# Start-up rework: input row norms split into two groups, with load order, transposes and hi/lo splits re-interleaved across the engines

A Trainium2 kernel in raw Bass, reviewed for correctness before it was run.

## The reference

~~~python
import math
import jax
import jax.numpy as jnp
from jax import lax
import numpy as np
D_MODEL = 1024
BATCH = 1
SEQ = 512
DEPTH = 1
DEC_BATCH = 1
DEC_SEQ = 256
PAST_LEN = 128
A_HEADS = 4
A_HD = 64
A_VD = 2 * A_HD
A_ROT = A_HD // 4
A_THETA = 500000.0
Q_BLOCK = 128
R_HEADS = 4
R_DK = 64
R_DV = 2 * R_DK
R_CHUNK = 128
R_THETA = 10000.0
N_GROUPS = 4
EXPERTS_PER_GROUP = 8
N_EXPERTS = N_GROUPS * EXPERTS_PER_GROUP
TOP_K = 2
D_EXPERT = 512
EXPERT_BLOCK = 256
EPS = 1e-6
A_QK_W = A_HEADS * 2 * A_HD
A_V_W = A_HEADS * A_VD
R_QK_W = R_HEADS * R_DK
R_V_W = R_HEADS * R_DV
IN_WIDTHS = (A_QK_W, A_QK_W, A_V_W, R_QK_W, R_QK_W, R_V_W, R_V_W, D_MODEL, D_MODEL)
D_IN = sum(IN_WIDTHS)
kernel_name = 'hybrid_diffattn_retention_hmoe'
def rmsnorm(x, g=None):
    xf = x.astype(jnp.float32)
    y = xf * lax.rsqrt(jnp.mean(xf * xf, axis=-1, keepdims=True) + EPS)
    if g is not None:
        y = y * g.astype(jnp.float32)
    return y.astype(x.dtype)
def partial_rotary(x, pos, rot_dim, theta):
    inv = theta ** (-jnp.arange(0, rot_dim, 2, dtype=jnp.float32) / rot_dim)
    ang = pos[:, None] * inv[None, :]
    cos = jnp.cos(ang)
    sin = jnp.sin(ang)
    xf = x.astype(jnp.float32)
    half = rot_dim // 2
    x1 = xf[..., :half]
    x2 = xf[..., half:rot_dim]
    out = jnp.concatenate([x1 * cos - x2 * sin, x2 * cos + x1 * sin, xf[..., rot_dim:]], axis=-1)
    return out.astype(x.dtype)
def diff_attention(q, k, v, lam, subln_g, lam_init):
    B, S = q.shape[0], q.shape[1]
    pos = jnp.arange(S, dtype=jnp.float32)
    q = partial_rotary(jnp.transpose(q, (0, 2, 3, 1, 4)), pos, A_ROT, A_THETA)
    k = partial_rotary(jnp.transpose(k, (0, 2, 3, 1, 4)), pos, A_ROT, A_THETA)
    v = jnp.transpose(v, (0, 2, 1, 3))
    nb = S // Q_BLOCK
    qb = jnp.moveaxis(q.reshape(B, A_HEADS, 2, nb, Q_BLOCK, A_HD), 3, 0)
    scale = A_HD ** -0.5
    def one_block(qblk):
        s = jnp.einsum('bhcqd,bhckd->bhcqk', qblk, k, preferred_element_type=jnp.float32) * scale
        p = jax.nn.softmax(s, axis=-1)
        a = p[:, :, 0] - lam * p[:, :, 1]
        return jnp.einsum('bhqk,bhkv->bhqv', a.astype(v.dtype), v)
    o = lax.map(one_block, qb)
    o = jnp.transpose(o, (1, 0, 3, 2, 4)).reshape(B, S, A_HEADS, A_VD)
    o = rmsnorm(o, subln_g) * (1.0 - lam_init)
    return o.reshape(B, S, A_V_W)
def _decay_scan(u, decay, reverse):
    def step(state, u_i):
        return decay * state + u_i, state
    _, states = lax.scan(step, jnp.zeros_like(u[:, :, 0]), jnp.moveaxis(u, 2, 0), reverse=reverse)
    return jnp.moveaxis(states, 0, 2)
def retention(q, k, v, decay_f, decay_b):
    B, S = q.shape[0], q.shape[1]
    C = R_CHUNK
    n = S // C
    f32 = jnp.float32
    pos = jnp.arange(S, dtype=f32)
    qf = partial_rotary(jnp.transpose(q, (0, 2, 1, 3)).astype(f32), pos, R_DK, R_THETA)
    kf = partial_rotary(jnp.transpose(k, (0, 2, 1, 3)).astype(f32), pos, R_DK, R_THETA) * (R_DK ** -0.5)
    vf = jnp.transpose(v, (0, 2, 1, 3)).astype(f32)
    qc = qf.reshape(B, R_HEADS, n, C, R_DK)
    kc = kf.reshape(B, R_HEADS, n, C, R_DK)
    vc = vf.reshape(B, R_HEADS, n, C, R_DV)
    lgf = -jnp.exp(decay_f.astype(f32))[:, None]
    lgb = -jnp.exp(decay_b.astype(f32))[:, None]
    idx = jnp.arange(C, dtype=f32)
    rel = idx[:, None] - idx[None, :]
    mask = (jnp.where(rel >= 0, jnp.exp(lgf[:, :, None] * jnp.maximum(rel, 0.0)), 0.0)
            + jnp.where(rel < 0, jnp.exp(lgb[:, :, None] * jnp.maximum(-rel, 0.0)), 0.0))
    s = jnp.einsum('bhncd,bhnmd->bhncm', qc, kc) * mask[None, :, None]
    y = jnp.einsum('bhncm,bhnmv->bhncv', s, vc)
    uf = jnp.einsum('bhncd,bhncv->bhndv', kc * jnp.exp(lgf * (C - 1 - idx))[None, :, None, :, None], vc)
    sf = _decay_scan(uf, jnp.exp(lgf * C)[:, :, None], reverse=False)
    y = y + jnp.einsum('bhncd,bhndv->bhncv', qc * jnp.exp(lgf * (idx + 1))[None, :, None, :, None], sf)
    ub = jnp.einsum('bhncd,bhncv->bhndv', kc * jnp.exp(lgb * idx)[None, :, None, :, None], vc)
    sb = _decay_scan(ub, jnp.exp(lgb * C)[:, :, None], reverse=True)
    y = y + jnp.einsum('bhncd,bhndv->bhncv', qc * jnp.exp(lgb * (C - idx))[None, :, None, :, None], sb)
    y = rmsnorm(y.reshape(B, R_HEADS, S, R_DV))
    return jnp.transpose(y, (0, 2, 1, 3)).reshape(B, S, R_V_W).astype(v.dtype)
def token_mixer(xn, w_in, lam_q1, lam_k1, lam_q2, lam_k2, subln_g, ret_decay_f, ret_decay_b,
                w_pa, w_pb, w_out, lam_init):
    B, S, _ = xn.shape
    f32 = jnp.float32
    z = jnp.einsum('bsd,de->bse', xn, w_in)
    qa, ka, va, qr, kr, vr, gr, ga, gb = jnp.split(z, np.cumsum(IN_WIDTHS)[:-1].tolist(), axis=-1)
    lam = (jnp.exp(jnp.sum(lam_q1.astype(f32) * lam_k1.astype(f32)))
           - jnp.exp(jnp.sum(lam_q2.astype(f32) * lam_k2.astype(f32))) + lam_init)
    oa = diff_attention(qa.reshape(B, S, A_HEADS, 2, A_HD), ka.reshape(B, S, A_HEADS, 2, A_HD),
                        va.reshape(B, S, A_HEADS, A_VD), lam, subln_g, lam_init)
    ob = retention(qr.reshape(B, S, R_HEADS, R_DK), kr.reshape(B, S, R_HEADS, R_DK),
                   vr.reshape(B, S, R_HEADS, R_DV), ret_decay_f, ret_decay_b)
    ob = jax.nn.silu(gr) * ob
    merged = jax.nn.sigmoid(ga) * (oa @ w_pa) + jax.nn.sigmoid(gb) * (ob @ w_pb)
    return merged @ w_out
def hier_moe(xn, w_rg, b_rg, w_re, b_re, w1, w3, w2):
    B, S, D = xn.shape
    f32 = jnp.float32
    xt = xn.reshape(-1, D)
    T = xt.shape[0]
    lg = jnp.einsum('td,dg->tg', xt, w_rg, preferred_element_type=f32) + b_rg.astype(f32)
    pg_top, g_sel = lax.top_k(jax.nn.softmax(lg, axis=-1), 1)
    le = jnp.einsum('td,gde->tge', xt, w_re, preferred_element_type=f32) + b_re.astype(f32)
    le = jnp.take_along_axis(le, g_sel[:, :, None], axis=1)[:, 0]
    pe_top, e_sel = lax.top_k(jax.nn.softmax(le, axis=-1), TOP_K)
    gate = pg_top * pe_top / jnp.sum(pe_top, axis=-1, keepdims=True)
    expert_id = (g_sel * EXPERTS_PER_GROUP + e_sel).reshape(-1)
    A = T * TOP_K
    tok = jnp.repeat(jnp.arange(T, dtype=jnp.int32), TOP_K)
    g_flat = gate.reshape(-1)
    order = jnp.argsort(expert_id)
    e_s = expert_id[order]
    tok_s = tok[order]
    g_s = g_flat[order]
    counts = jnp.bincount(expert_id, length=N_EXPERTS)
    start = jnp.cumsum(counts) - counts
    padded = (counts + EXPERT_BLOCK - 1) // EXPERT_BLOCK * EXPERT_BLOCK
    pend = jnp.cumsum(padded)
    pstart = pend - padded
    dest = pstart[e_s] + (jnp.arange(A, dtype=jnp.int32) - start[e_s])
    n_blocks = -(-A // EXPERT_BLOCK) + N_EXPERTS
    P = n_blocks * EXPERT_BLOCK
    slot_tok = jnp.zeros((P,), jnp.int32).at[dest].set(tok_s)
    slot_gate = jnp.zeros((P,), f32).at[dest].set(g_s)
    block_start = jnp.arange(n_blocks, dtype=pend.dtype) * EXPERT_BLOCK
    block_expert = jnp.minimum(jnp.searchsorted(pend, block_start, side='right'), N_EXPERTS - 1)
    def run_block(args):
        toks, gts, e = args
        xb = xt[toks]
        h = jax.nn.silu(xb @ w1[e]) * (xb @ w3[e])
        return (h @ w2[e]) * gts[:, None].astype(xt.dtype)
    yb = lax.map(run_block, (slot_tok.reshape(n_blocks, EXPERT_BLOCK),
                             slot_gate.reshape(n_blocks, EXPERT_BLOCK), block_expert))
    out = jnp.zeros_like(xt).at[slot_tok].add(yb.reshape(P, D))
    return out.reshape(B, S, D)
def trunk(x, attn_norm_g, w_in, lam_q1, lam_k1, lam_q2, lam_k2, subln_g, ret_decay_f, ret_decay_b,
          w_pa, w_pb, w_out, ffn_norm_g, w_rg, b_rg, w_re, b_re, w1, w3, w2, final_norm_g):
    for l in range(DEPTH):
        lam_init = 0.8 - 0.6 * math.exp(-0.3 * l)
        x = x + token_mixer(rmsnorm(x, attn_norm_g[l]), w_in[l], lam_q1[l], lam_k1[l], lam_q2[l],
                            lam_k2[l], subln_g[l], ret_decay_f[l], ret_decay_b[l], w_pa[l], w_pb[l],
                            w_out[l], lam_init)
        x = x + hier_moe(rmsnorm(x, ffn_norm_g[l]), w_rg[l], b_rg[l], w_re[l], b_re[l],
                         w1[l], w3[l], w2[l])
    return rmsnorm(x, final_norm_g)
def setup_inputs(seed: int = 0) -> dict:
    key = jax.random.key(seed)
    ks = jax.random.split(key, 24)
    f32 = jnp.float32
    def nrm(k, shape, scale):
        return jax.random.normal(k, shape, f32) * scale
    base_decay = jnp.log(-jnp.log1p(-(2.0 ** (-5.0 - jnp.arange(R_HEADS, dtype=f32)))))
    return {
        'x_prompt': nrm(ks[0], (BATCH, SEQ, D_MODEL), 1.0),
        'x_sample': nrm(ks[1], (DEC_BATCH, DEC_SEQ, D_MODEL), 1.0),
        'attn_norm_g': 1.0 + nrm(ks[2], (DEPTH, D_MODEL), 0.02),
        'w_in': nrm(ks[3], (DEPTH, D_MODEL, D_IN), D_MODEL ** -0.5),
        'lam_q1': nrm(ks[4], (DEPTH, A_HD), 0.1),
        'lam_k1': nrm(ks[5], (DEPTH, A_HD), 0.1),
        'lam_q2': nrm(ks[6], (DEPTH, A_HD), 0.1),
        'lam_k2': nrm(ks[7], (DEPTH, A_HD), 0.1),
        'subln_g': 1.0 + nrm(ks[8], (DEPTH, A_VD), 0.02),
        'ret_decay_f': base_decay[None, :] + nrm(ks[9], (DEPTH, R_HEADS), 0.05),
        'ret_decay_b': base_decay[None, :] + nrm(ks[10], (DEPTH, R_HEADS), 0.05),
        'w_pa': nrm(ks[11], (DEPTH, A_V_W, D_MODEL), A_V_W ** -0.5),
        'w_pb': nrm(ks[12], (DEPTH, R_V_W, D_MODEL), R_V_W ** -0.5),
        'w_out': nrm(ks[13], (DEPTH, D_MODEL, D_MODEL), D_MODEL ** -0.5),
        'ffn_norm_g': 1.0 + nrm(ks[14], (DEPTH, D_MODEL), 0.02),
        'w_rg': nrm(ks[15], (DEPTH, D_MODEL, N_GROUPS), D_MODEL ** -0.5),
        'b_rg': nrm(ks[16], (DEPTH, N_GROUPS), 0.01),
        'w_re': nrm(ks[17], (DEPTH, N_GROUPS, D_MODEL, EXPERTS_PER_GROUP), D_MODEL ** -0.5),
        'b_re': nrm(ks[18], (DEPTH, N_GROUPS, EXPERTS_PER_GROUP), 0.01),
        'w1': nrm(ks[19], (DEPTH, N_EXPERTS, D_MODEL, D_EXPERT), D_MODEL ** -0.5),
        'w3': nrm(ks[20], (DEPTH, N_EXPERTS, D_MODEL, D_EXPERT), D_MODEL ** -0.5),
        'w2': nrm(ks[21], (DEPTH, N_EXPERTS, D_EXPERT, D_MODEL), D_EXPERT ** -0.5),
        'final_norm_g': 1.0 + nrm(ks[22], (D_MODEL,), 0.02),
    }
def reference(x_prompt, x_sample, attn_norm_g, w_in, lam_q1, lam_k1, lam_q2, lam_k2, subln_g,
              ret_decay_f, ret_decay_b, w_pa, w_pb, w_out, ffn_norm_g, w_rg, b_rg, w_re, b_re,
              w1, w3, w2, final_norm_g):
    y_prompt = trunk(x_prompt, attn_norm_g, w_in, lam_q1, lam_k1, lam_q2, lam_k2, subln_g,
                     ret_decay_f, ret_decay_b, w_pa, w_pb, w_out, ffn_norm_g, w_rg, b_rg, w_re,
                     b_re, w1, w3, w2, final_norm_g)
    y_sample = trunk(x_sample, attn_norm_g, w_in, lam_q1, lam_k1, lam_q2, lam_k2, subln_g,
                     ret_decay_f, ret_decay_b, w_pa, w_pb, w_out, ffn_norm_g, w_rg, b_rg, w_re,
                     b_re, w1, w3, w2, final_norm_g)
    return (y_prompt, y_sample)
_drawn_inputs = setup_inputs
def setup_inputs(seed=0):
    import zlib
    import numpy as np
    out = dict(_drawn_inputs(seed))
    spreads = {}
    factors = {'subln_g': 2.948,
     'b_rg': 15.713,
     'b_re': 7.74,
     'final_norm_g': 22.544,
     'ffn_norm_g': 2.703}
    for name, (base, spread) in spreads.items():
        noise = np.random.default_rng([zlib.crc32(name.encode()), seed]).standard_normal(out[name].shape)
        drawn = base * np.exp(spread * noise) if base else spread * noise
        out[name] = jnp.asarray(drawn.astype(out[name].dtype))
    for name, factor in factors.items():
        out[name] = (out[name] * factor).astype(out[name].dtype)
    return out
~~~

## The kernel before

This version passed the check below.

Parts that the change does not touch are left out, as marked.

~~~python
from contextlib import ExitStack
import concourse.bass as bass
from concourse import mybir
F32 = mybir.dt.float32
F32R = mybir.dt.float32r
I32 = mybir.dt.int32
U32 = mybir.dt.uint32
ALU = mybir.AluOpType
ACT = mybir.ActivationFunctionType
AX = mybir.AxisListType
P = 128
D = 1024
KC = D // P
SEQS = (512, 256)
T = sum(SEQS)
NT = T // P
H = 4
HD = 64
VD = 128
D_IN = 5120
NCH = D_IN // 512
C_Q, C_V, C_R, C_VR, C_GR, C_GA, C_GB = 0, 1024, 1536, 2048, 2560, 3072, 4096
NG, EPG = 4, 8
NE = NG * EPG
FF = 512
CAP = 128
MAXB = T // CAP
NOV = (2 * T) // (CAP + 1)
NB = NE + NOV
QR = CAP // 4
EPS = 1e-6
LAM_INIT = 0.8 - 0.6
KB = 1024
RELW = 7 * P
PIECE = 2048
RAWS = 6
HLS = 4
ZP = 2 * NCH
PP = 8
PRE = ZP + PP
P_HI = (3, 0, 1, 2)
P_LO = (0, 1, 2, 3)
# ... lines 43 to 49 left out
NCST = _n
def constants():
# ... lines 52 to 57 left out
    put("ident", np.eye(P))
    put("tri", (i[:, None] < i[None, :]).astype(np.float32))
    put("ones", 1.0)
    put("rel", np.arange(RELW)[None, :] - 3 * P - i[:, None])
    for rot, theta, cn, sn in ((16, 500000.0, "cosA", "sinA"), (64, 10000.0, "cosR", "sinR")):
        inv = np.float32(theta) ** (-np.arange(0, rot, 2, dtype=np.float32) / np.float32(rot))
        inv = inv.astype(np.float32)
        ang = (np.arange(512, dtype=np.float32)[:, None] * inv[None, :]).astype(np.float32)
        for f, n in ((np.cos, cn), (np.sin, sn)):
            v = f(ang.astype(np.float64)).astype(np.float32).reshape(4, P, rot // 2)
# ... lines 68 to 74 left out
    put("quart", QR * np.arange(1, 4))
    put("tok", i[:, None] + P * np.arange(NT)[None, :])
    return t
def hybrid_layer(nc, A):
    ctx = ExitStack()
    base = (nc.sbuf_base + 63) // 64 * 64
    RAW_O, HL_O, D_O, E_O = 0, 48 * KB, 112 * KB, 160 * KB
# ... lines 82 to 85 left out
    wlo = [at(f"wlo{s}", HL_O + (HLS + s) * 8 * KB, [P, PIECE], F32R) for s in range(HLS)]
    xTh = at("xTh", D_O, [P, KC, T], F32R)
    xTl = at("xTl", D_O + 24 * KB, [P, KC, T], F32R)
    oTh = [at(f"oTh{b}", D_O + b * 12 * KB, [P, H, T], F32R) for b in range(2)]
    oTl = [at(f"oTl{b}", D_O + (2 + b) * 12 * KB, [P, H, T], F32R) for b in range(2)]
# ... lines 91 to 93 left out
    CST_O = E_O
    cst = at("cst", CST_O, [P, NCST])
    W_O = CST_O + (NCST * 4 + 63) // 64 * 64
# ... lines 97 to 104 left out
    gn1 = small("gn1", [P, KC])
    ssq = small("ssq", [P, 32])
    rstd = small("rstd", [P, 32])
    rs_a = small("rs_a", [P, 32])
    gsub = small("gsub", [P, 1])
    lamv = small("lamv", [P, 4])
    decay = small("decay", [P, 8])
    mx = small("mx", [P, 2, 2])
    nm = small("nm", [P, 2, 2])
    sume = small("sume", [P, 2, 2])
    rc = small("rc", [P, 2, 2])
    gates = small("gates", [P, 2, NT])
    slotf = small("slotf", [P, 2, NT])
    sloti = small("sloti", [P, 2, NT], U32)
    idxt = small("idxt", [P, NB + 1], I32)
    gq = small("gq", [P, 4, NT, NG])
    v6 = small("v6", [P, 9, NT])
    nbi = small("nbi", [1, 16], I32)
    quarters = small("quarters", [1, NB + 1], I32)
    idxb = small("idxb", [P, 1], I32)
    sdum = small("sdum", [P, 1])
    F_O = off[0]
    FREE = 212800 - F_O
    assert FREE >= 36 * KB + 2400, FREE
    xin = at("xin", F_O, [P, NT, D])
    zst = [at(f"zst{s}", F_O + 24 * KB + s * 2 * KB, [P, 512]) for s in range(4)]
    junk = at("junk", F_O + 32 * KB, [P, D])
    rt_sq = at("rt_sq", F_O + 24 * KB, [P, D])
    zrow = at("zrow", F_O + 36 * KB, [P, 256])
    lamr = at("lamr", F_O + 36 * KB, [P, 4, HD])
    rt_v = at("rt_v", F_O + 32 * KB, [P, 4, 128])
    rt_p = at("rt_p", F_O + 36 * KB, [P, 4, 128])
    zqk = [at("zqk0", F_O, [P, 4, 1024]), at("zqk1", RAW_O, [P, 2, 1024])]
    zr = [at("zr0", F_O + 16 * KB, [P, 4, 512]), at("zr1", RAW_O + 8 * KB, [P, 2, 512])]
    zv = [at("zv0", HL_O + 24 * KB, [P, 4, 512]), at("zv1", RAW_O + 12 * KB, [P, 2, 512])]
    zvr = [at("zvr0", HL_O + 32 * KB, [P, 4, 512]), at("zvr1", RAW_O + 16 * KB, [P, 2, 512])]
    zgr = [at("zgr0", HL_O + 40 * KB, [P, 4, 512]), at("zgr1", RAW_O + 20 * KB, [P, 2, 512])]
    silu = [at("silu0", HL_O + 48 * KB, [P, 4, 512]), at("silu1", HL_O + 56 * KB, [P, 2, 512])]
    sqj = at("sqj", HL_O + 60 * KB, [P, 4, VD])
    qkT = at("qkT", HL_O, [P, 2, H, 512])
    rqkT = at("rqkT", HL_O + 16 * KB, [P, 2, 2, 512])
    wdec = at("wdec", RAW_O + 32 * KB, [P, H, RELW])
    prob = [at(f"prob{s}", F_O + s * 4 * KB, [P, 2, 512]) for s in range(2)]
    att = [at(f"att{s}", F_O + 8 * KB + s * 2 * KB, [P, 512]) for s in range(2)]
    attT = [at(f"attT{s}", F_O + 12 * KB + s * 2 * KB, [P, 512]) for s in range(2)]
    smk = [at(f"smk{s}", F_O + 16 * KB + s * 2 * KB, [P, 512]) for s in range(2)]
    oun = [at("oun0", F_O + 20 * KB, [P, 4, 512]), at("oun1", RAW_O, [P, 2, 512])]
    yun = [at("yun0", F_O + 28 * KB, [P, 4, 512]), at("yun1", RAW_O + 4 * KB, [P, 2, 512])]
    mg = at("mg", F_O, [P, NT, D])
    gat = [at(f"gat{s}", F_O + (24 + 4 * s) * KB, [P, 2, 512]) for s in range(2)]
    prd = [at(f"prd{s}", F_O + 32 * KB + s * 2 * KB, [P, 512]) for s in range(2)]
    xres = at("xres", F_O + 24 * KB, [P, D])
    g2 = at("g2", D_O + 40 * KB, [P, D])
    rT = at("rT", D_O + 44 * KB, [P, KC, P])
    rrow = [at(f"rrow{s}", F_O + (28 + 4 * s) * KB, [P, D]) for s in range(2)]
    wrt = at("wrt", F_O + 36 * KB, [P, KC, NG + NE])
    brt = at("brt", F_O + 36 * KB + 1280, [P, NG + NE])
    lg = at("lg", F_O + 36 * KB + 1536, [P, NT, NG + NE])
    sel = at("sel", D_O + 1 * KB, [P, NT, NE])
    A1 = at("A1", D_O + 2 * KB, [P, NT, NE])
# ... lines 165 to 176 left out
    XT_O = D_O
# ... lines 178 to 184 left out
    ystage = at("ystage", XT_O + 44 * KB, [P, D])
    ehi = whi + [at(f"whi{s}", F_O + s % 4 * 8 * KB, [P, PIECE], F32R) for s in (4, 5)]
    elo = wlo + [at(f"wlo{s}", F_O + (2 + s % 4) * 8 * KB, [P, PIECE], F32R) for s in (4, 5)]
    ya = [[at(f"ya{t}{k}", RAW_O + (2 * t + k) * 4 * KB, [P, D]) for k in range(2)] for t in range(NT)]
    gf = at("gf", HL_O, [P, D])
    yo = [at(f"yo{t}", HL_O + (1 + t) * 4 * KB, [P, D]) for t in range(NT)]
    fj = [at(f"fj{s}", HL_O + (7 + s) * 4 * KB, [P, D]) for s in range(2)]
    ps = [ctx.enter_context(nc.psum_tensor(f"ps{i}", [P, 512], F32)) for i in range(8)]
# ... lines 193 to 196 left out
    z_d = nc.dram_tensor("z_scratch", [T, D_IN], F32, kind="Internal").ap()
    xn_d = nc.dram_tensor("xn_scratch", [T, D], F32, kind="Internal").ap()
    y_d = nc.dram_tensor("y_scratch", [NB * CAP, D], F32, kind="Internal").ap()
    def sem(name):
        return ctx.enter_context(nc.semaphore(name))
    with ctx:
        s_cst = sem("s_cst")
        s_par = sem("s_par")
        s_x = [sem(f"s_xt{t}") for t in range(NT)]
        s_sqv = sem("s_sqv")
        s_raw = [sem(f"s_raw{s}") for s in range(RAWS)]
# ... lines 208 to 210 left out
        s_pe = sem("s_pe")
        s_sq = sem("s_sq")
        s_dv = sem("s_dv")
        s_rstd1 = sem("s_rstd1")
        s_xs = sem("s_xs")
        s_nT = sem("s_nT")
        s_nth = sem("s_nth")
        s_ntc = sem("s_ntc")
        s_ntl = sem("s_ntl")
        s_zmm = sem("s_zmm")
        s_zev = sem("s_zev")
# ... lines 222 to 308 left out
        block = ctx.enter_context(nc.Block())
        x_tiles = [A["x_prompt"][0, t * P:(t + 1) * P, :] for t in range(4)] + \
                  [A["x_sample"][0, t * P:(t + 1) * P, :] for t in range(2)]
        o_tiles = [A["y_prompt"][0, t * P:(t + 1) * P, :] for t in range(4)] + \
# ... lines 313 to 319 left out
        ZEROS = [(q, e, e + 8) for q in range(1, 4) for e in range(0, NE, 8)] + [(q, NE, NB) for q in range(4)]
        NZ = len(ZEROS)
        O_BANK = ((2, 3, 2, 3), (5, 7, 4, 6))
# ... lines 323 to 328 left out
        SEQ_NT = (4, 2)
        ITS = [(s, h, qt) for s in range(2) for h in range(H) for qt in range(SEQ_NT[s])]
        def rotary(eng, link, v, half, cs, sn, tmp):
            groups = v.shape[1]
            x1, x2_ = v[:, :, 0:half], v[:, :, half:2 * half]
            cb, sb = (a.unsqueeze(1).to_broadcast([P, groups, half]) for a in (cs, sn))
            r = [tmp[:, k, :].rearrange("p (g d) -> p g d", d=half) for k in range(4)]
            eng.tensor_tensor(r[0], x1, cb, ALU.mult)
            eng.tensor_tensor(r[1], x2_, sb, ALU.mult)
            eng.tensor_tensor(r[2], x2_, cb, ALU.mult)
            link(eng.tensor_tensor(r[3], x1, sb, ALU.mult))
            eng.tensor_tensor(x1, r[0], r[1], ALU.subtract)
            link(eng.tensor_tensor(x2_, r[2], r[3], ALU.add))
        @block.sync
        def _(sp):
            for t in range(2):
                sp.dma_start(xin[:, t, :], x_tiles[t]).then_inc(s_x[t], 16)
            sp.dma_start(cst[:, :], A["consts"]).then_inc(s_cst, 16)
            sp.dma_start(gn1[:, :], A["attn_norm_g"][0].rearrange("(p c) -> p c", c=KC)).then_inc(s_par, 16)
            sp.dma_start(gsub[:, :], A["subln_g"][0].rearrange("(p c) -> p c", c=1)).then_inc(s_par, 16)
            sp.dma_start(decay[:, 0:4], A["ret_decay_f"].partition_broadcast(P)[:, 0, :]).then_inc(s_par, 16)
            sp.dma_start(decay[:, 4:8], A["ret_decay_b"].partition_broadcast(P)[:, 0, :]).then_inc(s_par, 16)
            for k, n in enumerate(("lam_q1", "lam_k1", "lam_q2", "lam_k2")):
                sp.dma_start(lamr[:, k, :], A[n].partition_broadcast(P)[:, 0, :]).then_inc(s_par, 16)
            for t in range(2, NT):
                sp.dma_start(xin[:, t, :], x_tiles[t]).then_inc(s_x[t], 16)
            def z_piece(i, j):
                c = bass.ds(i * 1024 + (j // 2) * 512, 512)
                sp.dma_start(raw[j][:, :].rearrange("p (c n) -> p c n", n=512),
                             w_in[:, 4 * (j % 2):4 * (j % 2) + 4, c]).then_inc(s_raw[j], 16)
            for j in range(4):
                z_piece(0, j)
            def z_pieces(i):
                for j in range(4):
                    sp.wait_ge(s_lo, 4 * i + (j - 3))
                    z_piece(i, j)
            with sp.Fori(1, NCH // 2 - 1) as i:
                z_pieces(i)
            def z_rows(s, dst, c0, n, done):
                t0, nt = SEQ_T0[s], SEQ_NT[s]
                rows = z_d[t0 * P:(t0 + nt) * P, :].rearrange("(t p) n -> p t n", p=P)
                sp.dma_start(dst[s][:, :, :], rows[:, :, c0:c0 + n]).then_inc(done[s], 16)
            for k in range(4):
                sp.wait_ge(s_zst[k], 16 * 6 * NT // 4)
            z_rows(0, zqk, C_Q, 1024, s_zlq)
            z_rows(0, zr, C_R, 512, s_zlq)
            z_pieces(NCH // 2 - 1)
            sp.wait_ge(s_zmm, NCH * NT)
            z_rows(0, zv, C_V, 512, s_zlv)
            z_rows(0, zvr, C_VR, 512, s_zlv)
            z_rows(0, zgr, C_GR, 512, s_zlv)
            sp.wait_ge(s_lo, ZP)
            z_rows(1, zqk, C_Q, 1024, s_zlq)
# ... lines 382 to 433 left out
            for t in range(NT):
                if t == 0:
                    sp.wait_ge(s_mgd, 2 * NT)
                else:
                    sp.wait_ge(s_x2, 2 * t)
                sp.dma_start(xres[:, :], x_tiles[t]).then_inc(s_xr, 16)
            def e_pieces(b, e):
                for j in range(6):
# ... lines 442 to 465 left out
        def _(pe):
            def split_mm(out, ah, al, bh, bl, first, last):
                pe.matmul(out, ah, bh, start=first, stop=False)
                pe.matmul(out, ah, bl, start=False, stop=False)
                return pe.matmul(out, al, bh, start=False, stop=last)
            def input_columns(t):
                pe.wait_ge(s_xs, t + 1)
                for j in range(2):
                    n = 2 * t + j
                    if n >= 4:
                        pe.wait_ge(s_ntc, n - 3)
                    for c in range(4):
                        mm = pe.transpose(ps[4 + n % 4][:, c * P:(c + 1) * P],
                                          xin[:, t, 4 * j + c::KC], ident)
                    mm.then_inc(s_nT, 1)
            pe.wait_ge(s_cst, 16)
            input_columns(0)
            input_columns(1)
            def z_chunk(i, m):
                for t in range(NT):
                    if isinstance(i, int) and m == 0:
                        if t + 2 < NT:
                            input_columns(t + 2)
                        pe.wait_ge(s_nth, 2 * t + 2)
                        pe.wait_ge(s_ntl, 2 * t + 2)
                    bank = ps[(6 * m + t) % 4]
                    n = 12 * i + 6 * m + t
                    if not (isinstance(i, int) and i == 0 and 6 * m + t < 4):
                        pe.wait_ge(s_zev, n - 3)
                    for j in range(2):
                        s = 2 * m + j
                        if t == 0:
                            pe.wait_ge(s_lo, 4 * i + (s + 1))
                        for k in range(4):
                            c = 4 * j + k
                            mm = split_mm(bank[:, :], xTh[:, c, t * P:(t + 1) * P], xTl[:, c, t * P:(t + 1) * P],
                                          whi[s][:, k * 512:(k + 1) * 512], wlo[s][:, k * 512:(k + 1) * 512],
                                          c == 0, c == KC - 1)
                        if t == NT - 1 and j == 0:
                            mm.then_inc(s_pe, 1)
                    mm.then_inc(s_zmm, 1)
            z_chunk(0, 0)
            z_chunk(0, 1)
            with pe.Fori(1, NCH // 2) as i:
                z_chunk(i, 0)
                z_chunk(i, 1)
            def to_columns(s):
                for g in range(12):
                    G = 12 * s + g
# ... lines 515 to 522 left out
            def outputs_to_columns(s, b, h):
                O = 8 * s + 4 * b + h
# ... lines 525 to 540 left out
            def attend(s, i0):
                nt = SEQ_NT[s]
                S = nt * P
                i1 = i0 + H * nt
                def scores(n):
# ... lines 546 to 548 left out
                    for c in range(2):
                        rows = slice(c * HD, (c + 1) * HD)
                        out = ps[2 * (n % 2) + c][:, 0:S] if s == 0 else ps[n % 2][:, c * S:(c + 1) * S]
                        mm = pe.matmul(out, qkT[rows, 0, h, qt * P:(qt + 1) * P],
# ... lines 553 to 557 left out
                def ret_scores(n):
                    _, h, kt = ITS[n]
                    rows = slice((h % 2) * HD, (h % 2 + 1) * HD)
                    if n >= 1:
                        pe.wait_ge(s_rm, n)
# ... lines 563 to 705 left out
            def e_block(b, last):
# ... lines 707 to 729 left out
                for j in range(2):
                    q = 4 + j
                    rest_done(pe, b, q)
                    parts = [(k, n, slice(k * D + n * 512, k * D + n * 512 + 512)) for k in range(2) for n in range(2)]
                    for k, n, w in parts:
                        c = 2 * j + k
# ... lines 736 to 742 left out
                    if j == 0:
                        mm.then_inc(s_pe, 1)
                mm.then_inc(s_y, 1)
            x_to_columns(0, 0)
            x_to_columns(0, 1)
            pe.sem_inc(s_h1, 2)
            pe.sem_inc(s_hT, 1)
            pe.sem_inc(s_y, 1)
            with pe.Fori(0, nb - 1) as b:
                e_block(b, last=False)
            e_block(nb - 1, last=True)
        @block.scalar
        def _(act):
            def hi_piece(slot_raw, use, slot, freed=None):
                act.wait_ge(s_raw[slot_raw], 16 * use)
                if freed is not None:
                    act.wait_ge(*freed)
                act.activation(ehi[slot][:, :], raw[slot_raw][:, :], ACT.Copy).then_inc(s_hi, 1)
            act.wait_ge(s_lame, 1)
            act.activation(lamv[:, 2:4], lamv[:, 0:2], ACT.Exp).then_inc(s_lame, 1)
            act.activation(decay[:, :], decay[:, :], ACT.Exp).then_inc(s_decay, 1)
            for t in range(0, NT, 2):
                act.wait_ge(s_x[t], 16)
                if t >= 2:
                    act.wait_ge(s_sq, t // 2)
                act.activation(junk[:, :], xin[:, t, :], ACT.Square, accum_out=ssq[:, t:t + 1]).then_inc(s_sq, 1)
            act.wait_ge(s_rstd1, 1)
            for t in range(NT):
                if t in (1, 3):
                    hi_piece(t // 2, 1, t // 2)
                act.mul(xin[:, t, :], xin[:, t, :], rstd[:, t:t + 1]).then_inc(s_xs, 1)
            for n in range(2 * NT):
                act.wait_ge(s_ntc, n + 1)
                act.activation(xTh[:, 4 * (n % 2):4 * (n % 2) + 4, (n // 2) * P:(n // 2 + 1) * P],
                               junk[:, (n % 2) * 512:(n % 2 + 1) * 512].rearrange("p (c k) -> p c k", k=P),
                               ACT.Copy).then_inc(s_nth, 1)
            def z_out(i, m, t):
                n = 12 * i + 6 * m + t
                k = (6 * m + t) % 4
                act.wait_ge(s_zmm, n + 1)
                if not (isinstance(i, int) and i == 0 and 6 * m + t < 4):
                    act.wait_ge(s_zst[k], 48 * i + 16 * ((6 * m + t) // 4))
                act.activation(zst[k][:, :], ps[k][:, :], ACT.Copy).then_inc(s_zev, 1)
            def z_step(i, last=False):
                first = isinstance(i, int) and i == 0
                for m in range(2):
                    for t in range(NT):
                        z_out(i, m, t)
                        if t in (0, 2):
                            j = t // 2
                            if m == 0:
                                hi_piece(2 + j, i + 1, 2 + j,
                                         None if first else (s_zmm, 12 * i) if j else (s_pe, 2 * i))
                            elif not last:
                                hi_piece(j, i + 2, j, (s_zmm, 12 * i + 6) if j else (s_pe, 2 * i + 1))
            z_step(0)
            with act.Fori(1, NCH // 2 - 1) as i:
# ... lines 800 to 804 left out
            def columns_out(s):
                S = SEQ_NT[s] * P
                for g in range(12):
# ... lines 808 to 810 left out
                    dst = qkT[:, g // 4, g % 4, 0:S] if g < 8 else rqkT[:, (g - 8) // 2, g % 2, 0:S]
                    act.activation(dst, ps[4 + 2 * (g % 2)][:, 0:S], ACT.Copy).then_inc(s_qTc, 1)
            n_sq = [0]
            def square(src, col):
                q = n_sq[0]
                n_sq[0] += 1
                if q >= 4:
                    act.wait_ge(s_osq, q - 3)
                act.activation(sqj[:, q % 4, :], src, ACT.Square, accum_out=ssq[:, col:col + 1]).then_inc(s_osq, 1)
            def attend(s, i0):
                nt = SEQ_NT[s]
                S = nt * P
                i1 = i0 + H * nt
                def exps(n):
# ... lines 825 to 827 left out
                    for c in range(2):
                        src = ps[2 * (n % 2) + c][:, 0:S] if s == 0 else ps[n % 2][:, c * S:(c + 1) * S]
                        e = act.activation(prob[n % 2][:, c, 0:S], src, ACT.Exp,
                                           bias=nm[:, n % 2, c:c + 1], scale=HD ** -0.5,
                                           accum_out=sume[:, n % 2, c:c + 1])
                    e.then_inc(s_ex, 1)
                def squares(n):
# ... lines 835 to 842 left out
                for n in range(i0, i1):
# ... lines 844 to 854 left out
                    if n >= 2:
                        act.wait_ge(s_o, n - 1)
                    act.activation(attT[n % 2][:, 0:S], ps[4][:, 0:S], ACT.Copy).then_inc(s_aTc, 1)
                    if s == 1 and n > i0:
                        columns_hi(0, n - i0 - 1)
                    if s == 1 and n == i0 + 4:
                        act.wait_ge(s_o, 16)
                        act.wait_ge(s_ry, 16)
                        hi_piece(3, 6, P_HI[0])
                squares(i1 - 2)
                squares(i1 - 1)
# ... lines 866 to 873 left out
            def columns_hi(s, q):
# ... lines 875 to 877 left out
                act.activation(oTh[b][:, h, cols], ps[O_BANK[s][h]][:, 0:SEQ_NT[s] * P], ACT.Copy,
                               scale=gsub[:, 0:1] if b == 0 else 1.0).then_inc(s_oTh, 1)
            columns_out(0)
            attend(0, 0)
# ... lines 882 to 910 left out
            def merged_hi(t):
                for j in range(2):
# ... lines 913 to 916 left out
                    act.activation(mTh[t % 2][:, 4 * j:4 * j + 4, :].rearrange("p c k -> p (c k)"),
                                   ps[4 + n % 2][:, :], ACT.Copy).then_inc(s_mTh, 1)
            def route_copy(t):
                for j in range(2):
# ... lines 921 to 923 left out
                    act.activation(rT[:, 4 * j:4 * j + 4, :].rearrange("p c k -> p (c k)"),
                                   ps[j][:, :], ACT.Copy).then_inc(s_rTc, 1)
            merged_hi(0)
            merge_hi(6)
            merge_hi(7)
            for t in range(NT):
# ... lines 930 to 934 left out
                if t >= 2:
                    act.wait_ge(s_rst[t % 2], 16 * (t // 2))
                    act.wait_ge(s_rTm, 2 * (t - 1))
                act.activation(rrow[t % 2][:, :], x2[:, t, :], ACT.Square, accum_out=ssq[:, t:t + 1]).then_inc(s_sq2, 1)
            route_copy(NT - 1)
            for j in range(6):
# ... lines 941 to 946 left out
            def x_hi(n, j):
                act.wait_ge(s_eT, n * 2 + (j + 1))
                act.activation(eTh[:, 4 * j:4 * j + 4, :].rearrange("p c k -> p (c k)"), ps[2 + j][:, :],
                               ACT.Copy).then_inc(s_eTh, 1)
            def e_hi(b, j):
                freed = ((s_pe, 3 * b + NCH), (s_h1, 2 * b + 1), (s_pe, 3 * b + (NCH + 1)),
                         (s_h1, 2 * b + 2), (s_pe, 3 * b + (NCH + 2)), (s_y, b + 1))[j]
                hi_piece(j, b + (7, 7, 7, 8, 3, 2)[j], j, freed)
            def e_block(b, last):
                act.activation(sdum[:, :], cst[:, 0:1], ACT.Sigmoid)
# ... lines 957 to 965 left out
                act.wait_ge(s_y, b + 1)
                act.activation(hTh[:, :, :].rearrange("p c k -> p (c k)"), ps[4][:, :], ACT.Copy).then_inc(s_hTh, 1)
                if not last:
                    x_hi(b + 1, 0)
# ... lines 970 to 974 left out
                for n in range(2):
                    act.activation(ystage[:, n * 512:(n + 1) * 512], ps[6 + n][:, :], ACT.Copy).then_inc(s_yc, 1)
                if not last:
                    e_hi(b + 1, 5)
            x_hi(0, 0)
            x_hi(0, 1)
            act.sem_inc(s_yc, 2)
            with act.Fori(0, nb - 1) as b:
                e_block(b, last=False)
            e_block(nb - 1, last=True)
            for t in range(NT):
                act.wait_ge(s_c2, t + 1)
                if t >= 2:
                    act.wait_ge(s_sq3, t - 1)
                act.activation(fj[t % 2][:, :], x2[:, t, :], ACT.Square, accum_out=ssq[:, t:t + 1]).then_inc(s_sq3, 1)
                if t >= 3 and t % 2 == 1:
                    act.wait_ge(s_rstd3, t // 2)
                    for u in (t - 3, t - 2):
                        act.mul(yo[u][:, :], x2[:, u, :], rstd[:, u:u + 1]).then_inc(s_ym, 1)
        @block.vector
        def _(dve):
            n_link = [0]
            def link(ins):
                n_link[0] += 1
                ins.then_inc(s_dv, 1)
                dve.wait_ge(s_dv, n_link[0])
            def lo_piece(slot_raw, slot, q, slot_hi=None):
                dve.wait_ge(s_hi, q)
                hi = ehi[slot if slot_hi is None else slot_hi]
                dve.tensor_tensor(elo[slot][:, :], raw[slot_raw][:, :], hi[:, :].bitcast(F32),
                                  ALU.subtract).then_inc(s_lo, 1)
            def rsqrt(c0, c1, n_mean, link):
                v, y, a = ssq[:, c0:c1], rstd[:, c0:c1], rs_a[:, c0:c1]
                link(dve.tensor_scalar(v, v, 1.0 / n_mean, EPS, ALU.mult, ALU.add))
                link(dve.tensor_scalar(a.bitcast(I32), v.bitcast(I32), 1, None, ALU.arith_shift_right))
                link(dve.tensor_scalar(y.bitcast(I32), a.bitcast(I32), -1.0, float(0x5f3759df), ALU.mult, ALU.add))
                for _ in range(3):
                    link(dve.scalar_tensor_tensor(out=a, in0=y, scalar=-0.5, in1=y, op0=ALU.mult, op1=ALU.mult))
                    link(dve.tensor_tensor(a, a, v, ALU.mult))
                    link(dve.scalar_tensor_tensor(out=y, in0=a, scalar=1.5, in1=y, op0=ALU.add, op1=ALU.mult))
            dve.wait_ge(s_par, 16 * 8)
            for k in range(2):
                link(dve.tensor_tensor_reduce(out=lamr[:, 2 * k, :], in0=lamr[:, 2 * k, :], in1=lamr[:, 2 * k + 1, :],
                                              scale=1.0, scalar=0.0, op0=ALU.mult, op1=ALU.add,
                                              accum_out=lamv[:, k:k + 1]))
            dve.sem_inc(s_lame, 1)
            dve.wait_ge(s_lame, 2)
            link(dve.tensor_tensor(lamv[:, 0:1], lamv[:, 3:4], lamv[:, 2:3], ALU.subtract))
            link(dve.tensor_scalar(lamv[:, 0:1], lamv[:, 0:1], -LAM_INIT, None, ALU.add))
            link(dve.tensor_scalar(gsub[:, :], gsub[:, :], 1.0 - LAM_INIT, None, ALU.mult))
            dve.sem_inc(s_gsub, 1)
            dve.wait_ge(s_decay, 1)
            link(dve.tensor_scalar(decay[:, 0:4], decay[:, 0:4], -1.0, None, ALU.mult))
            for t in range(1, NT, 2):
                dve.wait_ge(s_x[t], 16)
                link(dve.tensor_tensor_reduce(out=rt_sq[:, :], in0=xin[:, t, :], in1=xin[:, t, :], scale=1.0, scalar=0.0,
                                              op0=ALU.mult, op1=ALU.add, accum_out=ssq[:, t:t + 1]))
            dve.wait_ge(s_sq, NT // 2)
            rsqrt(0, NT, D, link)
            dve.sem_inc(s_rstd1, 1)
            for j in range(2):
                lo_piece(j, j, j + 1)
            def half_columns(n):
                return junk[:, n % 2 * 512:(n % 2 + 1) * 512].rearrange("p (c k) -> p c k", k=P)
            def input_gain(n):
                dve.wait_ge(s_nT, n + 1)
                if n >= 2:
                    dve.wait_ge(s_ntl, n - 1)
                    dve.wait_ge(s_nth, n - 1)
                dve.tensor_tensor(half_columns(n), ps[4 + n % 4][:, :].rearrange("p (c k) -> p c k", k=P),
                                  gn1[:, 4 * (n % 2):4 * (n % 2) + 4].unsqueeze(2).to_broadcast([P, 4, P]),
                                  ALU.mult).then_inc(s_ntc, 1)
            input_gain(0)
            for n in range(2 * NT):
                if n + 1 < 2 * NT:
                    input_gain(n + 1)
                dve.wait_ge(s_nth, n + 1)
                sl = (slice(None), slice(4 * (n % 2), 4 * (n % 2) + 4), slice(n // 2 * P, (n // 2 + 1) * P))
                dve.tensor_tensor(xTl[sl], half_columns(n), xTh[sl].bitcast(F32), ALU.subtract).then_inc(s_ntl, 1)
            for j in range(2, 4):
                lo_piece(j, j, j + 1)
            def z_lo(i):
                for j in range(4):
                    lo_piece(j, j, 4 * i + (j + 1))
            for h in range(H):
                link(dve.tensor_scalar(wdec[:, h, :], C("rel"), 0.0, decay[:, h:h + 1], ALU.max, ALU.mult))
                link(dve.tensor_scalar(junk[:, 0:RELW], C("rel"), 0.0, decay[:, 4 + h:5 + h], ALU.min, ALU.mult))
                link(dve.tensor_tensor(wdec[:, h, :], wdec[:, h, :], junk[:, 0:RELW], ALU.add))
            dve.sem_inc(s_warg, 1)
            with dve.Fori(1, NCH // 2 - 1) as i:
                z_lo(i)
            z_lo(NCH // 2 - 1)
            dve.wait_ge(s_zlq[0], 32)
            for t in range(4):
                v = zqk[0][:, t, :].rearrange("p (g d) -> p g d", d=HD)
                rotary(dve, link, v, 8, C("cosA")[:, t * 8:(t + 1) * 8], C("sinA")[:, t * 8:(t + 1) * 8], rt_v)
                for k in range(2):
                    v = zr[0][:, t, k * 256:(k + 1) * 256].rearrange("p (g d) -> p g d", d=HD)
                    rotary(dve, link, v, 32, C("cosR")[:, t * 32:(t + 1) * 32], C("sinR")[:, t * 32:(t + 1) * 32],
                           rt_v)
            dve.sem_inc(s_rotv, 1)
            def attend(s, i0):
                nt = SEQ_NT[s]
                S = nt * P
                i1 = i0 + H * nt
                def maxes(n):
# ... lines 1081 to 1085 left out
                    else:
                        link(dve.tensor_reduce(mx[:, n % 2, :], ps[n % 2][:, 0:2 * S].rearrange("p (c k) -> p c k", c=2),
                                               AX.X, ALU.max))
                    dve.tensor_scalar(nm[:, n % 2, :], mx[:, n % 2, :], -HD ** -0.5, None,
                                      ALU.mult).then_inc(s_mx, 1)
                def weights(n):
# ... lines 1092 to 1109 left out
                def outputs(n):
                    _, h, qt = ITS[n]
                    dve.wait_ge(s_o, n + 1)
                    dve.tensor_scalar(oun[s][:, qt, h * VD:(h + 1) * VD], ps[5][:, (n % 4) * VD:(n % 4 + 1) * VD],
                                      rc[:, n % 2, 0:1], None, ALU.mult).then_inc(s_oc, 1)
                    if qt == nt - 1:
                        dve.wait_ge(s_ry, n + 1)
# ... lines 1117 to 1136 left out
            def norms(s):
                w = 8 * SEQ_NT[s]
                dve.wait_ge(s_osq, w if s == 0 else 32 + w)
                rsqrt(0, w, VD, link)
                dve.sem_inc(s_rstd2, 1)
            def normalise(s, h):
# ... lines 1143 to 1152 left out
            def columns_lo(s, q):
# ... lines 1154 to 1156 left out
                dve.scalar_tensor_tensor(out=oTl[b][:, h, cols], in0=ps[O_BANK[s][h]][:, 0:SEQ_NT[s] * P],
                                         scalar=gsub[:, 0:1] if b == 0 else 1.0,
                                         in1=oTh[b][:, h, cols].bitcast(F32),
                                         op0=ALU.mult, op1=ALU.subtract).then_inc(s_oTl, 1)
            def merge_lo(p):
                lo_piece((3 + p) % RAWS, P_LO[p % 4], ZP + p + 1, P_HI[p % 4])
# ... lines 1163 to 1200 left out
            def merged_lo(t):
                for j in range(2):
                    n = 2 * t + j
                    dve.wait_ge(s_mTh, n + 1)
                    dve.tensor_tensor(mTl[t % 2][:, 4 * j:4 * j + 4, :].rearrange("p c k -> p (c k)"),
                                      ps[4 + n % 2][:, :],
                                      mTh[t % 2][:, 4 * j:4 * j + 4, :].rearrange("p c k -> p (c k)").bitcast(F32),
                                      ALU.subtract).then_inc(s_mTl, 1)
            def route_logits(t):
                dve.wait_ge(s_lg, t + 1)
# ... lines 1211 to 1262 left out
            BIG = 1.0e30
# ... lines 1264 to 1330 left out
            def x_lo(n, j):
                dve.wait_ge(s_eTh, n * 2 + (j + 1))
                dve.tensor_tensor(eTl[:, 4 * j:4 * j + 4, :].rearrange("p c k -> p (c k)"), ps[2 + j][:, :],
                                  eTh[:, 4 * j:4 * j + 4, :].rearrange("p c k -> p (c k)").bitcast(F32),
                                  ALU.subtract).then_inc(s_eTl, 1)
            def e_lo(b, j):
                lo_piece(j, j, 6 * b + (PRE + j + 1))
            def e_block(b, last):
# ... lines 1339 to 1347 left out
                dve.tensor_tensor(hTl[:, :, :].rearrange("p c k -> p (c k)"), ps[4][:, :],
                                  hTh[:, :, :].rearrange("p c k -> p (c k)").bitcast(F32),
                                  ALU.subtract).then_inc(s_hTl, 1)
                if not last:
                    x_lo(b + 1, 0)
# ... lines 1353 to 1385 left out
        def _(pool):
# ... lines 1387 to 1421 left out
            pool.tensor_tensor(elo[P_LO[0]][:, :], raw[3][:, :], ehi[P_HI[0]][:, :].bitcast(F32),
                               ALU.subtract).then_inc(s_lo, 1)
            for t in range(NT):
                pool.wait_ge(s_rr, t + 1)
                pool.dma_start(xn_d[t * P:(t + 1) * P, :], rrow[t % 2][:, :]).then_inc(s_rst[t % 2], 16)
            for j in range(4):
                pool.wait_ge(s_hi, PRE + j + 1)
                pool.tensor_tensor(elo[j][:, :], raw[j][:, :], ehi[j][:, :].bitcast(F32),
                                   ALU.subtract).then_inc(s_lo1 if j == 1 else s_lo, 1)
            for k in range(2):
                pool.wait_ge(s_rst[k], 16 * NT // 2)
# ... lines 1433 to 1458 left out
            with pool.Fori(0, nb - 1) as b:
                pool.wait_ge(s_hi, 6 * b + (PRE + 8))
                pool.tensor_tensor(elo[1][:, :], raw[1][:, :], ehi[1][:, :].bitcast(F32),
                                   ALU.subtract).then_inc(s_lo1, 1)
                pool.wait_ge(s_eT, 2 * b + 4)
                gather(b + 2)
# ... lines 1465 to 1478 left out
_INS = ['x_prompt', 'x_sample', 'attn_norm_g', 'w_in', 'lam_q1', 'lam_k1', 'lam_q2', 'lam_k2', 'subln_g',
        'ret_decay_f', 'ret_decay_b', 'w_pa', 'w_pb', 'w_out', 'ffn_norm_g', 'w_rg', 'b_rg', 'w_re', 'b_re',
        'w1', 'w3', 'w2', 'final_norm_g']
_OUTS = [('y_prompt', (1, 512, D)), ('y_sample', (1, 256, D))]
def kernel(**inputs):
# ... lines 1484 to 1489 left out
    for name in _INS + ["consts"]:
        a = constants() if name == "consts" else _np.ascontiguousarray(inputs[name])
        arrays[f"in_{name}"] = a
        aps[name] = nc.dram_tensor(f"in_{name}", a.shape, _mybir.dt.from_np(a.dtype), kind="ExternalInput").ap()
    for name, shape in _OUTS:
        aps[name] = nc.dram_tensor(f"out_{name}", shape, _mybir.dt.float32, kind="ExternalOutput").ap()
# ... lines 1496 to 1499 left out
~~~

## The change

The change aims to let the first input projection start sooner. Rows 0 and 1 are normalised, transposed and split as soon as they arrive, and the other four rows follow as a second group while the first matmuls run. The first weight pieces are loaded between the row loads, and their hi/lo splits are placed between the row work on ScalarE and VectorE. The squares get scratch tiles of their own, so `junk` is left to the column staging and the later `wdec` use.

~~~diff
--- before.py
+++ after.py
@@ -128,9 +128,9 @@
     assert FREE >= 36 * KB + 2400, FREE
     xin = at("xin", F_O, [P, NT, D])
     zst = [at(f"zst{s}", F_O + 24 * KB + s * 2 * KB, [P, 512]) for s in range(4)]
     junk = at("junk", F_O + 32 * KB, [P, D])
-    rt_sq = at("rt_sq", F_O + 24 * KB, [P, D])
+    sqx = [at(f"sqx{s}", F_O + (24 + 4 * s) * KB, [P, D]) for s in range(2)]
     zrow = at("zrow", F_O + 36 * KB, [P, 256])
     lamr = at("lamr", F_O + 36 * KB, [P, 4, HD])
     rt_v = at("rt_v", F_O + 32 * KB, [P, 4, 128])
     rt_p = at("rt_p", F_O + 36 * KB, [P, 4, 128])
@@ -349,16 +349,19 @@
             sp.dma_start(decay[:, 0:4], A["ret_decay_f"].partition_broadcast(P)[:, 0, :]).then_inc(s_par, 16)
             sp.dma_start(decay[:, 4:8], A["ret_decay_b"].partition_broadcast(P)[:, 0, :]).then_inc(s_par, 16)
             for k, n in enumerate(("lam_q1", "lam_k1", "lam_q2", "lam_k2")):
                 sp.dma_start(lamr[:, k, :], A[n].partition_broadcast(P)[:, 0, :]).then_inc(s_par, 16)
-            for t in range(2, NT):
-                sp.dma_start(xin[:, t, :], x_tiles[t]).then_inc(s_x[t], 16)
             def z_piece(i, j):
                 c = bass.ds(i * 1024 + (j // 2) * 512, 512)
                 sp.dma_start(raw[j][:, :].rearrange("p (c n) -> p c n", n=512),
                              w_in[:, 4 * (j % 2):4 * (j % 2) + 4, c]).then_inc(s_raw[j], 16)
-            for j in range(4):
-                z_piece(0, j)
+            z_piece(0, 0)
+            for t in range(2, NT):
+                sp.dma_start(xin[:, t, :], x_tiles[t]).then_inc(s_x[t], 16)
+                if t == 3:
+                    z_piece(0, 1)
+            z_piece(0, 2)
+            z_piece(0, 3)
             def z_pieces(i):
                 for j in range(4):
                     sp.wait_ge(s_lo, 4 * i + (j - 3))
                     z_piece(i, j)
@@ -483,10 +486,10 @@
             input_columns(1)
             def z_chunk(i, m):
                 for t in range(NT):
                     if isinstance(i, int) and m == 0:
-                        if t + 2 < NT:
-                            input_columns(t + 2)
+                        if 1 <= t < NT - 1:
+                            input_columns(t + 1)
                         pe.wait_ge(s_nth, 2 * t + 2)
                         pe.wait_ge(s_ntl, 2 * t + 2)
                     bank = ps[(6 * m + t) % 4]
                     n = 12 * i + 6 * m + t
@@ -760,23 +763,40 @@
                 act.activation(ehi[slot][:, :], raw[slot_raw][:, :], ACT.Copy).then_inc(s_hi, 1)
             act.wait_ge(s_lame, 1)
             act.activation(lamv[:, 2:4], lamv[:, 0:2], ACT.Exp).then_inc(s_lame, 1)
             act.activation(decay[:, :], decay[:, :], ACT.Exp).then_inc(s_decay, 1)
-            for t in range(0, NT, 2):
+            def square_row(t):
                 act.wait_ge(s_x[t], 16)
-                if t >= 2:
+                if t:
                     act.wait_ge(s_sq, t // 2)
-                act.activation(junk[:, :], xin[:, t, :], ACT.Square, accum_out=ssq[:, t:t + 1]).then_inc(s_sq, 1)
+                act.activation(sqx[0][:, :], xin[:, t, :], ACT.Square, accum_out=ssq[:, t:t + 1]).then_inc(s_sq, 1)
+            def scale_row(t):
+                act.mul(xin[:, t, :], xin[:, t, :], rstd[:, t:t + 1]).then_inc(s_xs, 1)
+            def input_hi(t):
+                for n in (2 * t, 2 * t + 1):
+                    act.wait_ge(s_ntc, n + 1)
+                    act.activation(xTh[:, 4 * (n % 2):4 * (n % 2) + 4, t * P:(t + 1) * P],
+                                   junk[:, (n % 2) * 512:(n % 2 + 1) * 512].rearrange("p (c k) -> p c k", k=P),
+                                   ACT.Copy).then_inc(s_nth, 1)
+            square_row(0)
             act.wait_ge(s_rstd1, 1)
-            for t in range(NT):
-                if t in (1, 3):
-                    hi_piece(t // 2, 1, t // 2)
-                act.mul(xin[:, t, :], xin[:, t, :], rstd[:, t:t + 1]).then_inc(s_xs, 1)
-            for n in range(2 * NT):
-                act.wait_ge(s_ntc, n + 1)
-                act.activation(xTh[:, 4 * (n % 2):4 * (n % 2) + 4, (n // 2) * P:(n // 2 + 1) * P],
-                               junk[:, (n % 2) * 512:(n % 2 + 1) * 512].rearrange("p (c k) -> p c k", k=P),
-                               ACT.Copy).then_inc(s_nth, 1)
+            scale_row(0)
+            scale_row(1)
+            hi_piece(0, 1, 0)
+            input_hi(0)
+            hi_piece(1, 1, 1)
+            input_hi(1)
+            square_row(2)
+            square_row(4)
+            act.wait_ge(s_rstd1, 2)
+            scale_row(2)
+            scale_row(3)
+            input_hi(2)
+            scale_row(4)
+            input_hi(3)
+            scale_row(5)
+            input_hi(4)
+            input_hi(5)
             def z_out(i, m, t):
                 n = 12 * i + 6 * m + t
                 k = (6 * m + t) % 4
                 act.wait_ge(s_zmm, n + 1)
@@ -1024,17 +1044,16 @@
             link(dve.tensor_scalar(gsub[:, :], gsub[:, :], 1.0 - LAM_INIT, None, ALU.mult))
             dve.sem_inc(s_gsub, 1)
             dve.wait_ge(s_decay, 1)
             link(dve.tensor_scalar(decay[:, 0:4], decay[:, 0:4], -1.0, None, ALU.mult))
-            for t in range(1, NT, 2):
+            def square_row(t):
                 dve.wait_ge(s_x[t], 16)
-                link(dve.tensor_tensor_reduce(out=rt_sq[:, :], in0=xin[:, t, :], in1=xin[:, t, :], scale=1.0, scalar=0.0,
+                link(dve.tensor_tensor_reduce(out=sqx[1][:, :], in0=xin[:, t, :], in1=xin[:, t, :], scale=1.0, scalar=0.0,
                                               op0=ALU.mult, op1=ALU.add, accum_out=ssq[:, t:t + 1]))
-            dve.wait_ge(s_sq, NT // 2)
-            rsqrt(0, NT, D, link)
+            square_row(1)
+            dve.wait_ge(s_sq, 1)
+            rsqrt(0, 2, D, link)
             dve.sem_inc(s_rstd1, 1)
-            for j in range(2):
-                lo_piece(j, j, j + 1)
             def half_columns(n):
                 return junk[:, n % 2 * 512:(n % 2 + 1) * 512].rearrange("p (c k) -> p c k", k=P)
             def input_gain(n):
                 dve.wait_ge(s_nT, n + 1)
@@ -1043,15 +1062,26 @@
                     dve.wait_ge(s_nth, n - 1)
                 dve.tensor_tensor(half_columns(n), ps[4 + n % 4][:, :].rearrange("p (c k) -> p c k", k=P),
                                   gn1[:, 4 * (n % 2):4 * (n % 2) + 4].unsqueeze(2).to_broadcast([P, 4, P]),
                                   ALU.mult).then_inc(s_ntc, 1)
-            input_gain(0)
-            for n in range(2 * NT):
-                if n + 1 < 2 * NT:
-                    input_gain(n + 1)
-                dve.wait_ge(s_nth, n + 1)
-                sl = (slice(None), slice(4 * (n % 2), 4 * (n % 2) + 4), slice(n // 2 * P, (n // 2 + 1) * P))
-                dve.tensor_tensor(xTl[sl], half_columns(n), xTh[sl].bitcast(F32), ALU.subtract).then_inc(s_ntl, 1)
+            def input_columns(t):
+                input_gain(2 * t)
+                input_gain(2 * t + 1)
+                for n in (2 * t, 2 * t + 1):
+                    dve.wait_ge(s_nth, n + 1)
+                    sl = (slice(None), slice(4 * (n % 2), 4 * (n % 2) + 4), slice(t * P, (t + 1) * P))
+                    dve.tensor_tensor(xTl[sl], half_columns(n), xTh[sl].bitcast(F32), ALU.subtract).then_inc(s_ntl, 1)
+            lo_piece(0, 0, 1)
+            input_columns(0)
+            lo_piece(1, 1, 2)
+            input_columns(1)
+            square_row(3)
+            square_row(5)
+            dve.wait_ge(s_sq, NT // 2)
+            rsqrt(2, NT, D, link)
+            dve.sem_inc(s_rstd1, 1)
+            for t in range(2, NT):
+                input_columns(t)
             for j in range(2, 4):
                 lo_piece(j, j, j + 1)
             def z_lo(i):
                 for j in range(4):
~~~

## The check

The check is the build for the chip, then a run in the instruction-level simulator with its race detector on. The run must end, and the outputs must be finite and agree with the reference within bounds. The ways it can end:

A. it passes
B. a data race: two accesses to the same memory (SBUF, PSUM or DRAM) that nothing orders, a PSUM bank conflict among them
C. a semaphore race: a wait that different increments can meet, or an increment or clear that is not ordered with a wait and can change what the wait sees
D. deadlock or hang: instructions wait on each other for ever, whether the build finds the cycle, the simulator stops, or the run times out
E. NaN or inf turns up in an output or on the way
F. wrong values: finite, but they differ from the reference by more than the check allows
G. a read of memory that was never written or still holds another tile's data, or an access out of bounds
H. the build refuses the kernel: no space, an operand or instruction that the hardware rules do not allow, or a check of the builder such as low-precision accumulation
I. the chip stops the program with an error

## The review, before the run

**Scratch memory (most risk).** `sqx[0]` covers F_O+24..28 KB and `sqx[1]` covers 28..32 KB. These are the bytes of `zst[0..1]` and `zst[2..3]`.
- ScalarE is the only writer of `sqx[0]`. Its three writes are chained by `act.wait_ge(s_sq, t // 2)`, at 1 and then 2.
- VectorE is the only writer of `sqx[1]`, and every write goes through `link`.
- The first `z_out` write to `zst` comes after `act.wait_ge(s_rstd1, 2)`. VectorE raises that count only after `dve.wait_ge(s_sq, NT // 2)` and its own linked squares. Both tiles are therefore finished before staging starts.
- `junk` now has only VectorE as its early writer. `input_gain(n)` waits for `s_ntl` and `s_nth` at n-1, which covers both readers of that half.
- The later `wdec` use of `junk` follows `s_nth` ≥ 12.

**Norm columns.** `rsqrt(0, 2, ...)` touches columns 0..1 of `ssq`, `rstd` and `rs_a`. `rsqrt(2, NT, ...)` touches columns 2..5. ScalarE reads `rstd` columns 0 and 1 for the first group, and the bytes are disjoint from those of the second group. Column 0 is guarded by `s_sq` ≥ 1. Columns 2 and 4 are guarded by `s_sq` ≥ 3. The odd columns are linked.

**In-place scaling of `xin`.** Rows 1, 3 and 5 are waited for on `s_x` only by VectorE, and ScalarE inherits that order through `s_rstd1` at 1 or 2. Scaling runs in row order 0..5, so `s_xs` ≥ t+1 still names the right row for the transposes.

**Counts.**
- `s_sq` reaches 3.
- `s_rstd1` reaches 2, incremented only by VectorE.
- `s_nth`, `s_ntc`, `s_ntl` and `s_nT` each reach 12 in order.
- `s_hi` and `s_lo` keep the order 0, 1, 2, 3.
- The refill of `raw[0]` still waits for `s_lo` ≥ 1, which implies that the hi copy has been read.

**Deadlock trace.**
- Once the constants are in (`s_cst`), TensorE transposes rows 0 and 1 before any matmul and needs only `s_xs` = 2. ScalarE supplies this before `hi_piece(0, 1, 0)`.
- VectorE runs `lo_piece(0)`, columns 0, `lo_piece(1)`, columns 1. ScalarE runs `hi_piece(0)`, `input_hi(0)`, `hi_piece(1)`, `input_hi(1)`. The orders match.
- TensorE at t=0 needs `s_lo` = 1 and 2, and both come without further help from TensorE.
- At t=1, `input_columns(2)` waits for `s_xs` = 3. That needs `s_rstd1` = 2, then `s_sq` = 3, then `input_hi(1)`. The last depends only on transposes already issued.
- At t=3, `s_xs` = 5 needs `input_hi(2)`, hence `s_ntc` = 6 from the row-2 transposes issued at t=1. At t=4, `s_xs` = 6 needs `input_hi(3)`, from transposes issued at t=2.
- The tightest place is t=4, where TensorE waits for `s_zev` ≥ 1 to reuse bank 0. ScalarE reaches `z_out(0, 0, 0)` only after `input_hi(5)`, which needs the row-5 transposes. The condition `1 <= t < NT - 1` issues `input_columns(5)` at t=4 ahead of that wait, so the cycle stays open. One row later would hang.
- `lo_piece(2)` and `lo_piece(3)` need `s_hi` = 3 and 4, from z outputs 0 and 2 of the first chunk. Those are complete before TensorE asks for `s_lo` = 3.

**PSUM.** Transposes use banks 4..7 and projections use banks 0..3. Bank 4+n%4 is rewritten after `s_ntc` ≥ n-3, which covers its only reader, `input_gain(n-4)`.

**Load order.** Every DMA keeps its own semaphore (`s_x[t]`, `s_raw[j]`). SP waits on nothing before the loop, so moving `z_piece(0, 0)` and `z_piece(0, 1)` forward cannot block.

**Numerics and shapes.** The per-row formulas, slices and dtypes are unchanged. Each half of `junk` is fully written before it is read.

**Least trusted place.** The three-engine interleave around t=4 of the first chunk deserves the least trust. After it comes the unseen GpSimd start-up code, which could touch F_O+28..32 KB or refer to `rt_sq`. Nothing visible refers to `rt_sq` after the change.

Chances: A 92%, B 2.5%, C 1%, D 2%, E 0.5%, F 0.5%, G 0.5%, H 0.8%, I 0.2%.

Forecast: A

## The result

The version passed the check.

## Which parts matter

Each of these was run through the same check:

- the change without its part at lines 353 to 354 (from `for t in range(2, NT):`) of the kernel before: failed with a data race ("RaceCondition: Single-core race (core 0) / WRITE(xin_96) without proper synchronization with prior op WRITE(xin_96) that updates s_xt2 to 16, but this WRITE only waited on s_xt2 >= 0. Both are SDMA packets (numbered per (queue, engine) ring, over the whole run, in the order their producers registered them): prior is packets on HWDGE queue of SP (qSPDynamicHW) engines 0,1,2,3,4,5,6,7,8,9,10,11,12,13,14,15 (#11 on engine 0); current is packets on HWDGE queue of SP (qSPDynamicHW) engines 0,1,2,3,4,5,6,7,8,9,10,11,12,13,14,15 (#16 on engine 0): same ring (en")
- the change without its part at lines 764 to 778 (from `for t in range(0, NT, 2):`) of the kernel before: read memory that it had not written, or went out of bounds ("RuntimeError: Attempt to read data for sbuf tensor rstd_77 (id: 34) accessed memory that's uninitialized")

## Why

**The split norm and its two-step semaphore.** VectorE now runs `rsqrt(0, 2, D, link)` and later `rsqrt(2, NT, D, link)`, and raises `s_rstd1` after each. ScalarE scales rows 0 and 1 after `act.wait_ge(s_rstd1, 1)` and rows 2 to 5 after `act.wait_ge(s_rstd1, 2)`. So no `rstd` column is read before it is written.

The run that kept the old ScalarE sequence decides this place. There, one wait for a count of 1 precedes the scaling of all six rows. The value 1 now covers only columns 0 and 1, so the scale of row 2 reads an unwritten column of `rstd`. The tool reported uninitialized `rstd`. VectorE cannot supply the column in time: in its `input_columns(0)` it waits for `s_nth`, which the old ScalarE code raises only after all the scales.

The same chain protects the in-place scale of `xin`. The squares of rows 1, 3 and 5 are linked on VectorE before the `s_rstd1` count that lets ScalarE overwrite those rows.

**The row loads.** Each row is loaded once, and `s_x[t]` reaches 16 once. The run that left the old two-line load loop in place loaded rows 2 to 5 twice, and the detector reported a write-write race on `xin`. The numbers in the message fit the code. Eleven DMAs precede the first load of row 2, so it is #11 counting from zero. Three more rows and `z_piece(0, 0)` follow, and the second load of row 2 is #16. Both were on the same ring. The Trainium skill's page on DMA says the same queue does not order two DMAs. SP waited on nothing between them.

**Scratch.** `square_row(2)` follows `input_hi(1)` on ScalarE. VectorE's subtract for n=3 may still be reading a half of `junk` at that time, and ScalarE waits on no `s_ntl`. With the squares still going to `junk`, nothing would order the two (not run). They go to `sqx[0]` instead. Both `sqx` tiles share bytes with `zst`. ScalarE's first `z_out` comes after `s_rstd1` reaches 2, which follows all three counts of `s_sq` and VectorE's linked squares.

**Order between ScalarE and VectorE.** ScalarE runs `hi_piece(0, 1, 0)`, `input_hi(0)`, `hi_piece(1, 1, 1)`, `input_hi(1)`. VectorE runs `lo_piece(0, 0, 1)`, `input_columns(0)`, `lo_piece(1, 1, 2)`, `input_columns(1)`. Suppose both low pieces had stayed ahead of the columns. VectorE would wait at `lo_piece(1, 1, 2)` for `s_hi` 2. ScalarE raises that only after `input_hi(0)`, which waits for `s_ntc` 1 from VectorE's later `input_gain(0)`. That is a deadlock (not run).

**Order with TensorE.** At t=4 of the first chunk TensorE issues `input_columns(5)` first, and then waits for `s_zev` 1 to reuse bank 0. ScalarE raises `s_zev` in `z_out`, after `input_hi(5)`, which needs those transposes through VectorE. Issuing row 5 at t=5 would close the cycle (not run). By reading, the old two-row lead would not hang either; it would hold the first matmul until row 2 is scaled (not run).

**Not settled.** Both failing runs mix old and new code. They show that removing the old load loop and the ScalarE edit are needed alongside the rest. They do not test the `sqx` move, the VectorE edit or the new transpose condition alone. Those rest on the full pass and on reading. The GpSimd start-up code is left out.

## On a chip

In the printed start-up code the order rests on semaphores and in-order engine streams, not on how fast a row or weight piece arrives, so a chip with other timings should keep it. That the rearranged start actually saves time is supported by nothing shown.

## The review in hindsight

The review forecast A, and the step that decided it was tracing three engines with actual counts. It stated that `s_rstd1` "reaches 2, incremented only by VectorE", and that the scale of row 2 needs the second count. The run with the old ScalarE sequence confirms this split: with one wait of 1, `rstd` is read unwritten. Its line "Every DMA keeps its own semaphore", true of the row loads though the eight parameter loads share `s_par`, together with one load per row is the condition that the duplicated-load run breaks.

Its deadlock trace found the narrowest place, t=4 with `s_zev` ≥ 1, and gave the line that keeps it open. Its worry about unseen GpSimd code was stated as unseen and weighted low, which was fair. No real flaw was found. It could have gone one step further by naming what the squares would have collided with had they stayed in `junk`: VectorE's subtract for n=3, which no `s_ntl` wait on ScalarE covers.

## What to carry to other kernels

When one normalisation is split into groups, the semaphore that meant "all done" now means "first group done", so recheck every wait on it and the columns read behind that wait; here an old wait of 1 led straight to an unwritten read. When a load is moved, make sure the old issue is gone, since two DMAs to the same bytes can race even on one ring; where two such loads are meant, check that the second is issued after a wait for the first one's full completion count.
